# A change to a kernel

A Trainium2 kernel in Tile. Each change is traced through the code before it is run; then its result is given, and at the end why.

## The inputs

From the reference program:

~~~python
D_MODEL = 2048
BATCH = 1
SEQ = 512
DEPTH = 1
MEM_LEN = 256
NORM_EPS = 1e-6
DA_HEADS = 8
DA_QK_DIM = 64
DA_V_DIM = 2 * DA_QK_DIM
DA_WIDTH = DA_HEADS * DA_V_DIM
Q_BLOCK = 128
HG_HEADS = 8
HG_DK = 128
HG_DV = 128
HG_WIDTH = HG_HEADS * HG_DV
HG_CHUNK = 64
MIX_WIDTH = DA_WIDTH + HG_WIDTH
DA_Q_COLS = DA_HEADS * 2 * DA_QK_DIM
DA_K_COLS = DA_HEADS * 2 * DA_QK_DIM
DA_V_COLS = DA_WIDTH
HG_KEY_COLS = HG_HEADS * HG_DK
HG_VAL_COLS = HG_HEADS * HG_DV
IN_SIZES = (DA_Q_COLS, DA_K_COLS, DA_V_COLS, HG_KEY_COLS, HG_KEY_COLS, HG_VAL_COLS, HG_VAL_COLS)
IN_COLS = sum(IN_SIZES)
IN_SPLITS = tuple(int(v) for v in np.cumsum(IN_SIZES)[:-1])
REL_BUCKETS = 32
REL_MAX_DIST = 128
CX_HEADS = 4
CX_HEAD_DIM = 128
CX_WIDTH = CX_HEADS * CX_HEAD_DIM
FFN_HIDDEN = ((8 * D_MODEL // 3 + 255) // 256) * 256
kernel_name = "hymba_style_diffattn_hgrn2_hybrid"
_drawn_inputs = setup_inputs
def setup_inputs(seed: int = 0) -> dict:
    key = jax.random.key(seed)
    ks = jax.random.split(key, 24)
    def w(k, shape, fan_in):
        return jax.random.normal(k, shape, jnp.float32) * fan_in ** -0.5
    def gain(k, shape):
        return 1.0 + 0.02 * jax.random.normal(k, shape, jnp.float32)
    return {
        "x": jax.random.normal(ks[0], (BATCH, SEQ, D_MODEL), jnp.float32),
        "mem": jax.random.normal(ks[1], (BATCH, MEM_LEN, D_MODEL), jnp.float32),
        "w_in": w(ks[2], (DEPTH, D_MODEL, IN_COLS), D_MODEL),
        "w_out": w(ks[3], (DEPTH, MIX_WIDTH, D_MODEL), MIX_WIDTH),
        "w_cq": w(ks[4], (DEPTH, D_MODEL, CX_WIDTH), D_MODEL),
        "w_ckv": w(ks[5], (DEPTH, D_MODEL, 2 * CX_WIDTH), D_MODEL),
        "w_co": w(ks[6], (DEPTH, CX_WIDTH, D_MODEL), CX_WIDTH),
        "w_ffn_in": w(ks[7], (DEPTH, D_MODEL, 2 * FFN_HIDDEN), D_MODEL),
        "w_ffn_out": w(ks[8], (DEPTH, FFN_HIDDEN, D_MODEL), FFN_HIDDEN),
        "mix_pre_g": gain(ks[9], (DEPTH, D_MODEL)),
        "mix_post_g": gain(ks[10], (DEPTH, D_MODEL)),
        "cross_pre_g": gain(ks[11], (DEPTH, D_MODEL)),
        "cross_post_g": gain(ks[12], (DEPTH, D_MODEL)),
        "mem_norm_g": gain(ks[13], (DEPTH, D_MODEL)),
        "ffn_pre_g": gain(ks[14], (DEPTH, D_MODEL)),
        "ffn_post_g": gain(ks[15], (DEPTH, D_MODEL)),
        "da_subln_g": gain(ks[16], (DEPTH, DA_V_DIM)),
        "hg_onorm_g": gain(ks[17], (DEPTH, HG_DV)),
        "lambda_q1": 0.1 * jax.random.normal(ks[18], (DEPTH, DA_QK_DIM), jnp.float32),
        "lambda_k1": 0.1 * jax.random.normal(ks[19], (DEPTH, DA_QK_DIM), jnp.float32),
        "lambda_q2": 0.1 * jax.random.normal(ks[20], (DEPTH, DA_QK_DIM), jnp.float32),
        "lambda_k2": 0.1 * jax.random.normal(ks[21], (DEPTH, DA_QK_DIM), jnp.float32),
        "hg_lb_logits": 0.5 * jax.random.normal(ks[22], (DEPTH, HG_KEY_COLS), jnp.float32),
        "rel_bias": 0.1 * jax.random.normal(ks[23], (REL_BUCKETS, DA_HEADS), jnp.float32),
    }
def setup_inputs(seed=0):
    import zlib
    import numpy as np
    out = dict(_drawn_inputs(seed))
    spreads = {}
    factors = {'mix_post_g': 3.597,
     'cross_pre_g': 4.543,
     'cross_post_g': 13.967,
     'mem_norm_g': 2.948,
     'ffn_pre_g': 10.896,
     'ffn_post_g': 22.075,
     'da_subln_g': 4.352,
     'hg_onorm_g': 6.153}
    for name, (base, spread) in spreads.items():
        noise = np.random.default_rng([zlib.crc32(name.encode()), seed]).standard_normal(out[name].shape)
        drawn = base * np.exp(spread * noise) if base else spread * noise
        out[name] = __import__('jax').numpy.asarray(drawn.astype(out[name].dtype))
    for name, factor in factors.items():
        out[name] = (out[name] * factor).astype(out[name].dtype)
    return out
~~~

## The kernel

This version passes the check below. Parts that the changes do not touch are left out, as marked.

~~~python
import itertools
import math
from contextlib import ExitStack
import numpy as np
import concourse.bass as bass
import concourse.tile as tile
from concourse import mybir
from concourse.masks import make_identity
F32 = mybir.dt.float32
F32R = mybir.dt.float32r
U8 = mybir.dt.uint8
I8 = mybir.dt.int8
U32 = mybir.dt.uint32
AF = mybir.ActivationFunctionType
ALU = mybir.AluOpType
AX = mybir.AxisListType
PSUM = bass.MemoryType.PSUM
DRAM = bass.MemoryType.DRAM
P = 128
S = 512
D = 2048
NT = S // P
NK = D // P
NH = 8
MEM = 256
CXH = 4
FH = 5632
NHID = FH // P
EPS = 1e-6
LAM_INIT = 0.8 - 0.6 * math.exp(-0.0)
DA_SCALE = 64 ** -0.5
CX_SCALE = 128 ** -0.5
NEG = -1e30
FLOOR = 2.0 ** -60
LN_FLOOR = 60.0 * math.log(2.0)
LEVELS = (64, 32, 16, 8, 4, 2)
HS = LEVELS + (1,)
R_QDA, R_KDA, R_VDA, R_F, R_QHG, R_I, R_G = (1024 * i for i in range(7))
C_HGON, C_DASUB, C_LB, C_LAM = 0, 1, 2, 10
NCOL = 10
G_MIXPRE, G_CXPRE, G_MEM, G_FFNPRE = range(4)
G_MIXPOST, G_CXPOST, G_FFNPOST = range(3)
CHUNK = [tuple(512 * c + P * j for j in range(4)) for c in range(4)]
NHALF = 2
NRES = 7
GROUPS = (9, 9, 8, 8, 8, 2)
def unit_plan():
    plan = []
    def a_form(w, col):
        plan.extend(("A", w, (col,), u) for u in range(2))
    def b_form(w, cols, kts):
        kts = tuple(kts)
        plan.extend(("B", w, tuple(cols), kts[i:i + 2]) for i in range(0, len(kts), 2))
    for h in range(NH):
        if h % 2 == 0:
            b_form("w_in", [r + hh * P for hh in (h, h + 1) for r in (R_VDA, R_I)], list(range(NK)))
        for r in (R_F, R_G, R_QDA, R_KDA, R_QHG):
            a_form("w_in", r + h * P)
    pairs = [k for h in range(NH) for k in (h, NH + h)]
    for c in range(4):
        b_form("w_out", CHUNK[c], pairs[:14])
    for half in range(2):
        for c in range(4):
            b_form("w_out", CHUNK[c], pairs[14:])
    for h in range(CXH):
        a_form("w_ckv", h * P)
    b_form("w_ckv", [512 + P * j for j in range(4)], list(range(NK)))
    for h in range(CXH):
        a_form("w_cq", h * P)
    for kts in ((0, 1), (2, 3)):
        for c in range(4):
            b_form("w_co", CHUNK[c], kts)
    for c in range(4):
        b_form("w_co", CHUNK[c], range(4))
    def ffn_in(t):
        a_form("w_ffn_in", t * P)
        a_form("w_ffn_in", FH + t * P)
    def ffn_out(t0, n):
        for c in range(4):
            b_form("w_ffn_out", CHUNK[c], range(t0, t0 + n))
    for half in range(2):
        for t in range(NHALF):
            ffn_in(t)
    t = 0
    for g, n in enumerate(GROUPS):
        first = True
        for i in range(n):
            if t + i >= NHALF:
                ffn_in(t + i)
            if first and g > 0 and g < len(GROUPS) - 1:
                ffn_out(t - GROUPS[g - 1], GROUPS[g - 1])
            first = False
        t += n
    ffn_out(t - GROUPS[-1] - GROUPS[-2], GROUPS[-2])
    ffn_out(t - GROUPS[-1], GROUPS[-1])
    return plan
def pack_weights(plan, ws):
    out = np.zeros((len(plan), P, 1024), np.float32)
    for i, (kind, w, cols, k) in enumerate(plan):
        src = ws[w]
        if kind == "A":
            blk = src[1024 * k:1024 * (k + 1), cols[0]:cols[0] + P]
            out[i] = blk.reshape(8, P, P).transpose(1, 0, 2).reshape(P, 1024)
        else:
            v = out[i].reshape(P, 2, 4, P)
            for a, kt in enumerate(k):
# ... lines 107 to 109 left out
def bucket_matrix():
    m = np.zeros((33, 384), np.float32)
    for u in range(384):
# ... lines 113 to 116 left out
        if dist < 16:
            b = dist
        else:
            b = min(16 + int(np.float32(np.log(np.float32(dist) / np.float32(16.0)))
                             / np.float32(math.log(8.0)) * np.float32(16.0)), 31)
# ... lines 122 to 124 left out
def level_masks():
    s = np.arange(P)[:, None]
    out = []
    for H in HS:
        t = np.arange(P).reshape(-1, 2, H)[:, 1, :].reshape(-1)
        out.append(np.tile((s // (2 * H) == t // (2 * H)) & (s % (2 * H) < H), (1, NT)))
    return np.concatenate(out, axis=1).astype(np.float32)
class Build:
    LA = 2
    def __init__(self, tc, io, plan):
        self.tc, self.nc, self.io, self.plan = tc, tc.nc, io, plan
        self.pos = 0
        self.extra = set(range(3, NRES)) | {len(plan) - 1}
        self.loaded = 0
        self.ready = {}
        self.hid = {}
        self.ahead = 100
        self.ease = False
        self.raw = {}
    def _load(self, i):
        if i < len(self.plan) and i not in self.raw:
            t = self.wraw.tile([P, 1024], F32, tag="raw", name=f"raw{i}")
            self.nc.sync.dma_start(t, self.io["w"][i])
            self.raw[i] = t
    def _split(self, i):
        if i < len(self.plan) and i not in self.ready:
            self._load(i)
            raw = self.raw.pop(i)
            pool = self.wextra if i in self.extra else self.wsp
            hi = pool.tile([P, 1024], F32R, tag="hi", name=f"hi{i}")
            lo = pool.tile([P, 1024], F32R, tag="lo", name=f"lo{i}")
            with self.tc.high_priority(self.ahead):
                self.nc.scalar.copy(hi, raw)
                eng = self.nc.gpsimd if self.ease and i % 3 == 2 else self.nc.vector
                eng.tensor_sub(lo, raw, hi.bitcast(F32))
            self.ready[i] = (hi, lo)
    def unit(self, want):
        i = self.pos
        assert self.plan[i] == want, (i, self.plan[i], want)
        self.pos += 1
        for j in range(i, i + self.LA + 1):
            self._split(j)
        for j in range(i + self.LA + 1, i + self.LA + 3):
            self._load(j)
        return self.ready.pop(i)
    def mm3(self, out, ah, al, bh, bl, start, stop):
        mm = self.nc.tensor.matmul
        mm(out, ah, bh, start=start, stop=False)
        mm(out, ah, bl, start=False, stop=False)
        mm(out, al, bh, start=False, stop=stop)
    def a_form(self, w, col, hTh, hTl, n=S, t0=0, tick=None):
        ps = self.psA.tile([P, 512], F32, tag="a", name="psa")
        for u in range(2):
# ... lines 178 to 180 left out
            for k in range(8):
                kt = 8 * u + k
                xh = hTh[kt // 4][:, kt % 4, t0:t0 + n]
                xl = hTl[kt // 4][:, kt % 4, t0:t0 + n]
                self.mm3(ps[:, :n], hi[:, k, :], lo[:, k, :], xh, xl, kt == 0, kt == NK - 1)
                if tick and k % 2 and (n > 256 or k % 4 == 3):
                    tick()
        return ps
    def b_form(self, w, cols, kts, xT, ntok=NT, tok0=0, tick=None):
        ps = [self.psA.tile([P, 512], F32, tag="a", name="psb4") for _ in range(ntok)]
        n = len(kts)
        for u in range(0, n, 2):
            two = tuple(kts[u:u + 2])
            hi, lo = self.unit(("B", w, tuple(cols), two))
            last = u + 2 >= n
            order = [(a, t) for a in range(len(two)) for t in range(ntok)]
            if last:
                order = [(a, t) for t in range(ntok) for a in range(len(two))]
            for a, t in order:
                i = u + a
                xh, xl = xT(i, tok0 + t)
                wh, wl = hi[:, 512 * a:512 * a + 512], lo[:, 512 * a:512 * a + 512]
                self.mm3(ps[t], xh, xl, wh, wl, i == 0, i == n - 1)
                if tick and order.index((a, t)) % 2:
                    tick()
        return ps
    def psb(self, name="psb"):
        return self.psB.tile([P, 512], F32, tag="b", name=name)
    def rsqrt_mean(self, ss, n, cols=1, out=None):
        v = self.small.tile([P, 4], F32, tag="rs", name="rs")
        self.nc.vector.tensor_scalar(v[:, :cols], ss, 1.0 / n, EPS, op0=ALU.mult, op1=ALU.add)
        r = self.small.tile([P, 4], F32, tag="rr", name="rr") if out is None else out
        self.nc.gpsimd.tensor_tensor(r[:, :cols], v[:, :cols], self.mhalf[:, :cols], op=ALU.pow)
        return r
    def to_hT(self, t, rows, gain, hTh, hTl, js, pool):
        nc = self.nc
        gcol = self.gcols[:, gain * NK:(gain + 1) * NK]
        for j in js:
            ps = self.psb("pst")
            for k in range(4):
                nc.tensor.transpose(ps[:, k * P:(k + 1) * P], rows[j][:, k * P:(k + 1) * P], self.ident)
            hn = pool.tile([P, 4, P], F32, tag="hn", name="hn", bufs=3)
            nc.vector.tensor_mul(hn, ps.rearrange("p (k t) -> p k t", t=P),
                                 gcol[:, 4 * j:4 * j + 4].unsqueeze(2).broadcast_to([P, 4, P]))
            dh = hTh[j][:, :, t * P:(t + 1) * P]
            nc.scalar.copy(dh, hn)
            eng = nc.gpsimd if j % 2 else nc.vector
            eng.tensor_sub(hTl[j][:, :, t * P:(t + 1) * P], hn, dh.bitcast(F32))
    def ht_tiles(self, n=S):
        h = [self.ht.tile([P, 4, 512], F32R, tag=f"h{j}", name=f"hTh{j}") for j in range(4)]
        l = [self.ht.tile([P, 4, 512], F32R, tag=f"l{j}", name=f"hTl{j}") for j in range(4)]
        return h, l
    def gain(self, pool, row):
        g = pool.tile([P, D], F32, tag="g", name=f"gain{row}")
        self.nc.sync.dma_start(g, self.io["gains"][row:row + 1, :].broadcast_to([P, D]))
        return g
    def load_rows(self, pool, src, t, tag="x"):
        out = []
        for c in range(4):
            x = pool.tile([P, 512], F32, tag=tag, name="xr")
            self.nc.sync.dma_start(x, src[t * P:(t + 1) * P, 512 * c:512 * c + 512])
            out.append(x)
        return out
    def row_rstd(self, rows, pool, out=None, both=False):
        nc = self.nc
        ss = self.small.tile([P, 4], F32, tag="ss", name="ss")
        for c in range(4):
            junk = pool.tile([P, 512], F32, tag="hn", name="junk", bufs=3)
            if both and c % 2:
                nc.vector.scalar_tensor_tensor(junk, rows[c], 1.0, rows[c], op0=ALU.mult, op1=ALU.mult,
                                               accum_out=ss[:, c:c + 1])
            else:
                nc.scalar.activation(junk, rows[c], AF.Square, accum_out=ss[:, c:c + 1])
        st = self.small.tile([P, 1], F32, tag="st", name="st")
        nc.vector.reduce_sum(st, ss, axis=AX.X)
        return self.rsqrt_mean(st, D, out=out)[:, 0:1]
    def pre_norm(self, t, rows, gain, hT, rn, pool):
        nc = self.nc
        self.to_hT(t, rows, gain, *hT, range(2), pool)
        yield
        self.to_hT(t, rows, gain, *hT, range(2, 4), pool)
        yield
        r = self.row_rstd(rows, pool, rn[0][:, t:t + 1])
        yield
        dg = self.diagp.tile([P, P], F32, tag="diag", name="diag")
        nc.vector.tensor_scalar(dg, self.ident, r, None, op0=ALU.mult)
        ps = self.psb("psn")
        nc.tensor.matmul(ps[:, :P], self.ones, dg, start=True, stop=True)
        nc.scalar.copy(rn[1][:, t * P:(t + 1) * P], ps[:, :P])
        yield
    def post_norm(self, t, rows, g, res, pool, dst):
        nc = self.nc
        xr = self.load_rows(pool, res, t) if pool is not None else res
        r = self.row_rstd(rows, pool or self.tailp)
        for c in range(4):
            nc.gpsimd.tensor_mul(rows[c], rows[c], g[:, 512 * c:512 * c + 512])
        yield
        for c in range(4):
            nc.vector.scalar_tensor_tensor(rows[c], rows[c], r, xr[c], op0=ALU.mult, op1=ALU.add)
            nc.sync.dma_start(dst[t * P:(t + 1) * P, 512 * c:512 * c + 512], rows[c])
    def chains(self, ts, rows, gpost, gpre, res, dst, hT, pool):
        def one(t):
            yield from self.post_norm(t, rows[t], gpost, res, pool, dst)
            yield from self.pre_norm(t, rows[t], gpre, hT, self.rn, pool)
        return self.in_turn(*(one(t) for t in ts))
    @staticmethod
    def ticker(gen, n=1, every=1):
        calls = itertools.count()
        def tick():
            if next(calls) % every == 0:
                for _ in range(n):
                    next(gen, None)
        return tick
    def constants(self, const, c1, scr):
        nc, io = self.nc, self.io
        cols = const.tile([P, NCOL], F32, name="cols")
        nc.sync.dma_start(cols, io["cols"])
        self.g_on = cols[:, C_HGON:C_HGON + 1]
        self.g_da = const.tile([P, 1], F32, name="g_da")
        nc.vector.tensor_scalar(self.g_da, cols[:, C_DASUB:C_DASUB + 1], 1.0 - LAM_INIT, None, op0=ALU.mult)
        lg = cols[:, C_LB:C_LB + NH]
        mx = scr.tile([P, NH], F32, name="lbmx")
        nc.vector.tensor_copy(mx, lg)
        ex = scr.tile([P, NH], F32, name="lbex")
        nc.vector.tensor_sub(ex, lg, mx)
        nc.scalar.activation(ex, ex, AF.Exp)
        rc = scr.tile([P, NH], F32, name="lbrc")
        nc.vector.reciprocal(rc, ex)
        p0 = scr.tile([P, NH], F32, name="lbp")
        nc.vector.tensor_mul(p0, ex, rc)
        self.lb = const.tile([P, NH], F32, name="lb")
        nc.vector.tensor_sub(self.lb, p0, p0)
        self.lb1 = const.tile([P, NH], F32, name="lb1")
        nc.vector.tensor_scalar(self.lb1, self.lb, -1.0, 1.0, op0=ALU.mult, op1=ALU.add)
        lam = scr.tile([P, 4, 64], F32, name="lamv")
        nc.sync.dma_start(lam, io["lams"].unsqueeze(0).broadcast_to([P, 4, 64]))
        lp = scr.tile([P, 2, 64], F32, name="lamp")
        nc.vector.tensor_mul(lp, lam[:, 0:4:2, :], lam[:, 1:4:2, :])
        ls = scr.tile([P, 2], F32, name="lams")
        nc.vector.reduce_sum(ls, lp, axis=AX.X)
        nc.scalar.activation(ls, ls, AF.Exp)
        self.nlam = const.tile([P, 1], F32, name="nlam")
        nc.vector.tensor_sub(self.nlam, ls[:, 1:2], ls[:, 0:1])
        nc.vector.tensor_scalar(self.nlam, self.nlam, 1.0, -LAM_INIT, op0=ALU.mult, op1=ALU.add)
        masks = c1.tile([P, 256 * len(HS)], U8, name="masks")
        for i in range(4):
            n = min(512, masks.shape[-1] - 512 * i)
            mf = self.acc.tile([P, 512], F32, tag="acc", name="mf")
            nc.sync.dma_start(mf[:, :n], io["masks"][:, 512 * i:512 * i + n])
            nc.vector.tensor_copy(masks[:, 512 * i:512 * i + n], mf[:, :n])
        self.masks = {H: masks[:, 256 * i:256 * (i + 1)] for i, H in enumerate(HS)}
    def bias_rows(self, scr, dram):
        nc, io = self.nc, self.io
        rb = scr.tile([33, NH], F32, name="rb")
        nc.vector.memset(rb[32:33, :], 1.0)
        nc.sync.dma_start(rb[0:32, :], io["rel_bias"])
        oh = scr.tile([33, 384], F32, name="oh")
        nc.sync.dma_start(oh, io["onehot"])
        ps = self.psb("psr")
        nc.tensor.matmul(ps[:NH, :384], rb, oh, start=True, stop=True)
        rt = scr.tile([NH, 384], F32, name="rt")
        nc.vector.tensor_copy(rt, ps[:NH, :384])
        self.rdram = dram.tile([NH, P, 384], F32, name="rdram")
        nc.sync.dma_start(self.rdram, rt.unsqueeze(1).broadcast_to([NH, P, 384]))
    def start(self, const, c1, scr, xs, dram):
        nc = self.nc
        rows = [self.load_rows(self.acc, self.io["x"], 0, "acc")]
        nc.scalar.preload_act_table_set("natural_log_exp_and_others")
        self.gcols = const.tile([P, 4 * NK], F32, name="gcols")
        nc.sync.dma_start(self.gcols, self.io["gcols"])
        self.ident = const.tile([P, P], F32, name="ident")
        make_identity(nc, self.ident)
        self.mhalf = const.tile([P, 4], F32, name="mhalf")
        nc.gpsimd.memset(self.mhalf, -0.5)
        self.ones = const.tile([P, P], F32, name="ones")
        nc.gpsimd.memset(self.ones, 1.0)
        self.rn = const.tile([P, NT], F32, name="rcol"), const.tile([P, S], F32, name="rrow")
        self._load(0)
        rows.append(self.load_rows(self.acc, self.io["x"], 1, "acc"))
        hTh, hTl = self.hT = self.ht_tiles()
        cols = [r + hh * P for hh in (0, 1) for r in (R_VDA, R_I)]
        self.vi = []
# ... lines 363 to 365 left out
        def part(t, ks):
            for i in ks:
                hi, lo = us[i // 2]
                sl = slice(512 * (i % 2), 512 * (i % 2) + 512)
                self.mm3(pss[t], hTh[i // 4][:, i % 4, t * P:(t + 1) * P], hTl[i // 4][:, i % 4, t * P:(t + 1) * P],
                         hi[:, sl], lo[:, sl], i == 0, i == NK - 1)
        for t in range(NT):
            if t >= 2:
                rows.append(self.load_rows(self.acc, self.io["x"], t, "acc"))
            norm = self.pre_norm(t, rows[t], G_MIXPRE, self.hT, self.rn, xs)
            next(norm)
            next(norm)
# ... lines 378 to 380 left out
            pss.append(self.psA.tile([P, 512], F32, tag="a", name="psv"))
# ... lines 382 to 386 left out
        for t in range(NT):
            part(t, range(2 * NRES, NK))
            v = self.vip.tile([P, 512], F32, tag="vi", name="vi")
# ... lines 390 to 394 left out
    def projections(self, h, hTh, hTl, tick):
        nc, at, R = self.nc, self.at, self.rn[1]
        if h % 2 == 0 and h:
# ... lines 398 to 402 left out
            for t in range(NT):
                v = self.vip.tile([P, 512], F32, tag="vi", name="vi")
# ... lines 405 to 408 left out
        z = at.tile([P, 2, S], F32, tag="z", name="z")
        ps = self.a_form("w_in", R_F + h * P, hTh, hTl, tick=tick)
        nc.vector.tensor_mul(z[:, 0, :], ps, R)
        ps = self.a_form("w_in", R_G + h * P, hTh, hTl, tick=tick)
        nc.vector.tensor_mul(z[:, 1, :], ps, R)
        r["z"] = z
        HALF = (slice(0, 64), slice(64, 128))
        qs = at.tile([P, 2, S], F32R, tag="qda", name="qda")
        ps = self.a_form("w_in", R_QDA + h * P, hTh, hTl, tick=tick)
        y = self.acc.tile([P, S], F32, tag="acc", name="qy")
        nc.vector.scalar_tensor_tensor(y, ps, DA_SCALE, R, op0=ALU.mult, op1=ALU.mult)
# ... lines 420 to 422 left out
        ks = at.tile([P, 2, S], F32R, tag="kda", name="kda")
        kl = at.tile([P, S], F32R, tag="kdl", name="kdl")
        ps = self.a_form("w_in", R_KDA + h * P, hTh, hTl, tick=tick)
        y = self.acc.tile([P, S], F32, tag="acc", name="ky")
# ... lines 427 to 432 left out
        qh = at.tile([P, S], F32, tag="qhg", name="qhg", bufs=2)
        ps = self.a_form("w_in", R_QHG + h * P, hTh, hTl, tick=tick)
# ... lines 435 to 437 left out
    def store_cat(self, h, which, make):
        nc = self.nc
        if h < NH - 1:
            c = self.acc.tile([P, 512], F32, tag="acc", name=f"cat{h}{which}")
            make(c)
            self.cat[(h, which)] = c
        else:
            c = self.at.tile([P, 512], F32, tag="M", name=f"cat{h}{which}")
            make(c)
            dh, dl = self.cat_dst(h, which)
            nc.scalar.copy(dh, c)
            nc.vector.tensor_sub(dl, c, dh.bitcast(F32))
    @staticmethod
    def in_turn(*gens):
        gens = list(gens)
        while gens:
            for g in list(gens):
                if next(g, "end") == "end":
                    gens.remove(g)
            yield
    def diff_attention(self, h, r):
        nc, at, small, vv = self.nc, self.at, self.small, r["v"]
        T = at.tile([P, 256], F32, tag="T", name="T")
# ... lines 461 to 464 left out
        oda = at.tile([P, NT, P], F32, tag="o", name="oda")
        sm = small.tile([P, 2, NT], F32, tag="sm", name="sm")
        ssd = small.tile([P, NT], F32, tag="ssd", name="ssd")
        for qt in range(NT):
# ... lines 469 to 471 left out
            for m in range(2):
# ... lines 473 to 477 left out
                nm = small.tile([P, 1], F32, tag="nm", name="nm")
                nc.vector.reduce_max(nm, ps[:, :w], axis=AX.X, negate=True)
                p = at.tile([P, 512], F32, tag="p", name="p", bufs=3)
# ... lines 481 to 486 left out
            cf = small.tile([P, 1], F32, tag="cf", name="cf")
# ... lines 488 to 494 left out
            aT = at.tile([P, 512], F32, tag="aT", name="aT")
# ... lines 496 to 502 left out
        r0 = small.tile([P, NT], F32, tag="r0", name="r0")
# ... lines 504 to 518 left out
    def recurrence(self, h, r):
        nc, at, small = self.nc, self.at, self.small
        z, qh, ii = r["z"], r["qh"], r["i"]
        A = at.tile([P, 2, S], F32, tag="A", name="A")
# ... lines 523 to 531 left out
        kk = at.tile([P, S], F32, tag="kk", name="kk")
        nc.vector.tensor_scalar(kk, f, -1.0, 1.0, op0=ALU.mult, op1=ALU.add)
        yield
        b = at.tile([P, S], F32, tag="b", name="b")
        lf = at.tile([P, S], F32, tag="M", name="lf")
        nc.vector.tensor_scalar(lf, f, FLOOR, None, op0=ALU.max)
        nc.scalar.activation(lf, lf, AF.Ln)
        zm = at.tile([P, S], F32, tag="M", name="zm")
# ... lines 540 to 545 left out
        AT = at.tile([P, NT, P], F32, tag="AT", name="AT")
        nc.gpsimd.memset(AT, 0.0)
        qk = at.tile([P, S], F32, tag="M", name="qk")
        nc.gpsimd.tensor_mul(qk, qh, kk)
        def tl(x, H):
            return x.rearrange("p (n two h) -> p n two h", two=2, h=H)
        def add_level(H, lhs, rhs):
            ps = self.psb("psl")
            for t in range(NT):
                nc.tensor.matmul(ps[:, 64 * t:64 * t + 64], lhs[:, t * P:(t + 1) * P], rhs(t), start=True, stop=True)
            nc.vector.copy_predicated(tl(AT.rearrange("p t s -> p (t s)"), H)[:, :, 1, :],
                                      self.masks[H].rearrange("p (n h) -> p n h", h=H),
                                      ps[:, :256].rearrange("p (n h) -> p n h", h=H))
        yield
        for H in LEVELS:
            M = at.tile([P, S], F32, tag="M", name="M")
# ... lines 562 to 571 left out
            if H == LEVELS[0]:
                qf = at.tile([P, S], F32, tag="qe", name="qf")[:, :256]
# ... lines 574 to 578 left out
                dg = small.tile([P, NT], F32, tag="dg", name="dg")
# ... lines 580 to 582 left out
        kd = at.tile([P, S], F32, tag="M", name="kd")
# ... lines 584 to 590 left out
        kdT = at.tile([P, S], F32, tag="M", name="kdT")
        nc.scalar.copy(kdT[:, :3 * P], pst[:, :3 * P])
        eb = at.tile([P, S], F32, tag="qe", name="eb")
# ... lines 594 to 599 left out
        St = at.tile([P, 3, P], F32, tag="S", name="St")
# ... lines 601 to 607 left out
        og = at.tile([P, NT, P], F32, tag="og", name="og")
        ssg = small.tile([P, NT], F32, tag="ssd", name="ssg")
        for t in range(NT):
# ... lines 611 to 615 left out
            sq = at.tile([P, P], F32, tag="sq", name="sq")
# ... lines 617 to 624 left out
        for t in range(NT):
            nc.tensor.transpose(pst[:, t * P:(t + 1) * P], og[:, t, :], self.ident)
        self.store_cat(h, 1, lambda dst: nc.vector.scalar_tensor_tensor(
            dst, pst, self.g_on, sg, op0=ALU.mult, op1=ALU.mult))
        yield
    def run(self):
        with ExitStack() as st:
            tc = self.tc
            pool = lambda name, bufs=1, **k: st.enter_context(tc.tile_pool(name=name, bufs=bufs, **k))
            const = pool("const")
            dram = pool("dram", space=DRAM)
            self.small = pool("small", 4)
            self.diagp = pool("diag", 2)
            self.wraw = pool("wraw", 3)
# ... lines 639 to 644 left out
            self.x1d = dram.tile([S, D], F32, name="x1d")
            self.x2d = dram.tile([S, D], F32, name="x2d")
            with tc.tile_pool(name="c1", bufs=1) as c1, tc.tile_pool(name="vi", bufs=8) as self.vip:
                with tc.tile_pool(name="scr", bufs=1) as scr, tc.tile_pool(name="xs", bufs=2) as xs, \
                        tc.tile_pool(name="wx", bufs=NRES - 3) as self.wextra:
                    self.start(const, c1, scr, xs, dram)
                with tc.tile_pool(name="at", bufs=1) as at:
# ... lines 652 to 656 left out
    def phase1(self):
        nc = self.nc
        hTh, hTl = self.hT
        bg = iter(())
        for h in range(NH):
            tick = self.ticker(bg, 1, 2 if h % 2 else 3)
            r = self.projections(h, hTh, hTl, tick)
            for _ in bg:
                pass
            bg = self.in_turn(self.recurrence(h, r), self.diff_attention(h, r))
        cth, ctl = self.ht_tiles()
        self.cat_dst = lambda h, w: (cth[(2 * h + w) // 4][:, (2 * h + w) % 4, :],
                                     ctl[(2 * h + w) // 4][:, (2 * h + w) % 4, :])
        for h in range(NH - 1):
            for w in range(2):
                dh, dl = self.cat_dst(h, w)
                c = self.cat.pop((h, w))
                nc.scalar.copy(dh, c)
                nc.vector.tensor_sub(dl, c, dh.bitcast(F32))
        self.ct = lambda i, t: (cth[i // 4][:, i % 4, t * P:(t + 1) * P], ctl[i // 4][:, i % 4, t * P:(t + 1) * P])
        self.rows = [[None] * 4 for _ in range(NT)]
        self.pairs = [k for h in range(NH) for k in (h, NH + h)]
        self.out_pass(range(2), self.ticker(bg))
        for _ in bg:
            pass
    def out_pass(self, chunks, tick):
        nc = self.nc
        for c in chunks:
            ps = self.b_form("w_out", CHUNK[c], self.pairs[:14], self.ct, tick=tick)
            for t in range(NT):
                a = self.acc.tile([P, 512], F32, tag="acc", name="mixed")
                nc.scalar.copy(a, ps[t])
                self.rows[t][c] = a
    def cross(self):
        nc, tc, io = self.nc, self.tc, self.io
        with ExitStack() as st:
            pool = lambda name, bufs=1: st.enter_context(tc.tile_pool(name=name, bufs=bufs))
            cx = pool("cx")
            kT = [cx.tile([P, MEM], F32, name=f"ckT{h}") for h in range(CXH)]
            vm = [cx.tile([P, 512], F32, name=f"cv{m}") for m in range(2)]
            rm = cx.tile([P, 2], F32, name="rmcol"), cx.tile([P, MEM], F32, name="rmrow")
            gp = pool("gp", 1)
            xp = pool("xp", 4)
            with tc.tile_pool(name="mp", bufs=1) as mp:
                mh = [mp.tile([P, 4, MEM], F32R, name=f"mh{j}") for j in range(4)]
                ml = [mp.tile([P, 4, MEM], F32R, name=f"ml{j}") for j in range(4)]
                bg = itertools.chain.from_iterable(
                    self.pre_norm(t, self.load_rows(xp, io["mem"], t), G_MEM, (mh, ml), rm, xp) for t in range(2))
                self.out_pass(range(2, 4), self.ticker(bg, 1, 4))
                for _ in bg:
                    pass
                gpost = self.gain(gp, G_MIXPOST)
                tick, todo = None, []
                self.ease = True
                for half in range(2):
                    for c in range(4):
                        ps = self.b_form("w_out", CHUNK[c], self.pairs[14:], lambda i, t: self.ct(14 + i, t),
                                         ntok=2, tok0=2 * half, tick=tick)
                        for i in range(2):
                            r = self.rows[2 * half + i][c]
                            with tc.high_priority(300):
                                nc.vector.tensor_add(r, r, ps[i])
                    if half == 0:
                        hT = self.ht_tiles()
                    gen = self.chains((2 * half, 2 * half + 1), self.rows, gpost, G_CXPRE, io["x"], self.x1d, hT, xp)
                    todo = itertools.chain(todo, gen)
                    tick = self.ticker(todo, 1, 2)
                for h in range(CXH):
                    ps = self.a_form("w_ckv", h * P, mh, ml, n=MEM, tick=tick)
                    nc.vector.tensor_mul(kT[h], ps[:, :MEM], rm[1])
                ps = self.b_form("w_ckv", [512 + P * j for j in range(4)], list(range(NK)),
                                 lambda i, t: (mh[i // 4][:, i % 4, t * P:(t + 1) * P],
                                               ml[i // 4][:, i % 4, t * P:(t + 1) * P]), ntok=2, tick=tick)
                for _ in todo:
                    pass
                self.ease = False
                for m in range(2):
                    nc.scalar.mul(vm[m], ps[m], rm[0][:, m:m + 1])
            ca = pool("ca")
            oTh = [ca.tile([P, S], F32R, name=f"coh{h}") for h in range(CXH)]
            oTl = [ca.tile([P, S], F32R, name=f"col{h}") for h in range(CXH)]
            def attend(h, qx):
                pT = ca.tile([P, 2, S], F32, tag="pT", name="pT")
                pp = []
                for u in range(2):
# ... lines 742 to 745 left out
                    nm = self.small.tile([P, 2], F32, tag="cnm", name="nm")
                    nc.vector.reduce_max(nm, ps, axis=AX.X, negate=True)
                    p = ca.tile([P, 2, MEM], F32, tag="cp", name="cp", bufs=2)
                    sm = self.small.tile([P, 2], F32, tag="csm", name="csm")
                    for i in range(2):
                        nc.scalar.activation(p[:, i, :], ps[:, i, :], AF.Exp, bias=nm[:, i:i + 1],
                                             accum_out=sm[:, i:i + 1])
                    rc = self.small.tile([P, 2], F32, tag="crc", name="crc")
                    nc.vector.reciprocal(rc, sm)
                    for i in range(2):
                        nc.vector.tensor_scalar(p[:, i, :], p[:, i, :], rc[:, i:i + 1], None, op0=ALU.mult)
                    pp.append(p)
                yield
                for u in range(2):
                    pst = self.psb("pct")
# ... lines 761 to 764 left out
                    nc.vector.tensor_copy(pT[:, :, 2 * u * P:2 * (u + 1) * P], pst.rearrange("p (m t) -> p m t", m=2))
                    yield
                po = self.psb("pco")
                for m in range(2):
                    nc.tensor.matmul(po, vm[m][:, h * P:(h + 1) * P], pT[:, m, :], start=m == 0, stop=m == 1)
                nc.scalar.copy(oTh[h], po)
                nc.vector.tensor_sub(oTl[h], po, oTh[h].bitcast(F32))
                yield
            bg = iter(())
            for h in range(CXH):
                ps = self.a_form("w_cq", h * P, *hT, tick=self.ticker(bg))
                for _ in bg:
                    pass
                qx = ca.tile([P, S], F32, tag="qx", name="qx", bufs=2)
                nc.vector.scalar_tensor_tensor(qx, ps, CX_SCALE, self.rn[1], op0=ALU.mult, op1=ALU.mult)
                bg = attend(h, qx)
            gpost = self.gain(gp, G_CXPOST)
            ox = lambda i, t: (oTh[i][:, t * P:(t + 1) * P], oTl[i][:, t * P:(t + 1) * P])
            rows = [[self.acc.tile([P, 512], F32, tag="acc", name="co") for _ in range(4)] for _ in range(NT)]
            hT = self.ht_tiles()
            chains = lambda ts: self.chains(ts, rows, gpost, G_FFNPRE, self.x1d, self.x2d, hT, xp)
            self.ease = True
            for kts in ((0, 1), (2, 3)):
                for c in range(4):
                    ps = self.b_form("w_co", CHUNK[c], kts, lambda i, t: ox(kts[i], t), ntok=2,
                                     tick=self.ticker(bg))
                    for i in range(2):
                        if kts[0] == 0:
                            nc.scalar.copy(rows[i][c], ps[i])
                        else:
                            nc.vector.tensor_add(rows[i][c], rows[i][c], ps[i])
                for _ in bg:
                    pass
            bg = chains((0, 1))
            for c in range(4):
                ps = self.b_form("w_co", CHUNK[c], list(range(4)), ox, ntok=2, tok0=2, tick=self.ticker(bg))
                for i in range(2):
                    nc.scalar.copy(rows[2 + i][c], ps[i])
            for _ in bg:
                pass
            bg = chains((2, 3))
            self.hT = hT
            self.hT = hT
            tick = self.ticker(bg)
            for t in range(NHALF):
                self.hid[t] = [self.acc.tile([P, 512], F32R, tag="acc", name=f"hid{t}") for _ in range(2)]
            for t0 in (0, 256):
                for t in range(NHALF):
                    self.ffn_in(t, t0, 256, xp, tick)
                for _ in bg:
                    pass
            self.ease = False
    def ffn_in(self, t, t0, n, pool, tick=None):
        nc = self.nc
        pg = self.a_form("w_ffn_in", t * P, *self.hT, n=n, t0=t0, tick=tick)
        pu = self.a_form("w_ffn_in", FH + t * P, *self.hT, n=n, t0=t0, tick=tick)
        R = self.rn[1][:, t0:t0 + n]
        s = pool.tile([P, 512], F32, tag="silu", name="silu", bufs=2)
        u = pool.tile([P, 512], F32, tag="up", name="up", bufs=1)
# ... lines 824 to 827 left out
        hh, hl = (v[:, t0:t0 + n] for v in self.hid[t])
        nc.scalar.copy(hh, s[:, :n])
        nc.vector.tensor_sub(hl, s[:, :n], hh.bitcast(F32))
    def ffn(self):
        nc, tc, io = self.nc, self.tc, self.io
        with ExitStack() as st:
            pool = lambda name, bufs=1: st.enter_context(tc.tile_pool(name=name, bufs=bufs))
# ... lines 835 to 837 left out
            self.wextra = pool("wlast", 1)
            self.tailp = pool("tail", 1)
            hid = self.hid
            rows = [[None] * 4 for _ in range(NT)]
            def ffn_in(t):
                hid[t] = [hp.tile([P, 512], F32R, tag=tag, name=f"{tag}{t}") for tag in ("hh", "hl")]
                self.ffn_in(t, 0, S, sp)
            def ffn_out(t0, n, first):
                kts = list(range(t0, t0 + n))
                x = lambda i, t: tuple(v[:, t * P:(t + 1) * P] for v in hid[kts[i]])
                for c in range(4):
                    ps = self.b_form_in(self.psB, "w_ffn_out", CHUNK[c], kts, x)
                    for t in range(NT):
                        if first:
                            rows[t][c] = self.acc.tile([P, 512], F32, tag="acc", name="fo")
                            nc.vector.tensor_copy(rows[t][c], ps[t])
                        else:
                            nc.vector.tensor_add(rows[t][c], rows[t][c], ps[t])
            t = 0
            for g, n in enumerate(GROUPS):
                for i in range(n):
                    if t + i >= NHALF:
                        ffn_in(t + i)
                    if i == 0 and 0 < g < len(GROUPS) - 1:
                        ffn_out(t - GROUPS[g - 1], GROUPS[g - 1], g == 1)
                t += n
            ffn_out(t - GROUPS[-1] - GROUPS[-2], GROUPS[-2], False)
            g = self.gain(gp, G_FFNPOST)
            x2 = []
            for i in range(NT):
                v = self.ht.tile([P, 4, 512], F32, tag=f"h{i}", name="x2r")
                nc.sync.dma_start(v.rearrange("p c n -> p (c n)"), self.x2d[i * P:(i + 1) * P, :])
                x2.append([v[:, c, :] for c in range(4)])
            kts = (t - 2, t - 1)
            us = [self.unit(("B", "w_ffn_out", CHUNK[c], kts)) for c in range(4)]
            for t in range(NT):
                for c in range(4):
                    hi, lo = us[c]
                    ps = self.psB.tile([P, 512], F32, tag="b", name="psf")
                    for a in range(2):
                        xh, xl = (v[:, t * P:(t + 1) * P] for v in hid[kts[a]])
                        self.mm3(ps, xh, xl, hi[:, 512 * a:512 * a + 512], lo[:, 512 * a:512 * a + 512],
                                 a == 0, a == 1)
                    nc.vector.tensor_add(rows[t][c], rows[t][c], ps)
                for _ in self.post_norm(t, rows[t], g, x2[t], None, io["out"]):
                    pass
    def b_form_in(self, psp, w, cols, kts, xT):
        keep, self.psA = self.psA, _Retag(psp, "b")
        try:
            return self.b_form(w, cols, kts, xT)
        finally:
            self.psA = keep
class _Retag:
    def __init__(self, pool, tag):
        self.pool, self.tag = pool, tag
    def tile(self, shape, dt, tag=None, name=None):
        return self.pool.tile(shape, dt, tag=self.tag, name=name)
class tc_at:
    BUFS = {"M": 3}
    def __init__(self, pool):
        self.pool = pool
    def tile(self, shape, dt, tag, name, bufs=None):
        return self.pool.tile(shape, dt, tag=tag, name=name, bufs=bufs or self.BUFS.get(tag, 1))
_W = ("w_in", "w_out", "w_cq", "w_ckv", "w_co", "w_ffn_in", "w_ffn_out")
_GPRE = ("mix_pre_g", "cross_pre_g", "mem_norm_g", "ffn_pre_g")
_GPOST = ("mix_post_g", "cross_post_g", "ffn_post_g")
_L = ("lambda_q1", "lambda_k1", "lambda_q2", "lambda_k2")
def kernel(**inputs):
    import concourse.bacc as bacc
    from concourse.bass_utils import run_bass_kernel_spmd
    a = {k: np.ascontiguousarray(np.asarray(v)) for k, v in inputs.items()}
    plan = unit_plan()
# ... lines 910 to 921 left out
    }
    nc = bacc.Bacc("TRN2", target_bir_lowering=False, num_devices=1)
    io = {k: nc.dram_tensor(f"in_{k}", v.shape, mybir.dt.from_np(v.dtype), kind="ExternalInput").ap()
          for k, v in arrays.items()}
    io["out"] = nc.dram_tensor("out_0", (S, D), F32, kind="ExternalOutput").ap()
    with tile.TileContext(nc) as tc:
        Build(tc, io, plan).run()
    r = run_bass_kernel_spmd(nc, [{f"in_{k}": v for k, v in arrays.items()}], core_ids=[0])
    return r.results[0]["out_0"].reshape(1, S, D)
~~~

## The check

Each version is built for the chip and then run in the instruction-level simulator with its race detector on. The run must end, and the outputs must be finite and agree with the reference within bounds. A version can fail by a data race, a semaphore race, a deadlock, NaN or inf, wrong values, a read of memory that it has not written, or a refusal by the build. The simulator fills memory that was never written with NaN and refuses most reads of bytes that still belong to an earlier tile. Tile gives a tile its slot at its first write; tiles of one tag take their slots in the order in which the code first writes them, while other ready work may be reordered; a deadlock over slots is found when the kernel is built. The race detector takes semaphore waits and drains, with what follows from them, as order. Queue order serves between TensorE's matmuls and transposes, except in the row-tile case below; on another engine it does not order a compute instruction's write after an earlier compute instruction's read, whatever the distance. It also counts as data races, when nothing orders them, two engines on one PSUM bank and 32-partition quadrant, reads included; two matmuls from different row tiles of one tiling mode into one bank and quadrant; and two Pool instructions in which different Q7 cores both read or both write the same 16 partitions, the cores being counted from each operand's start partition. A wait on an engine's compute instruction covers its earlier compute instructions. Most reads of SBUF or PSUM bytes last written under another tensor's name are refused, padding included.

## Change 1, to the kernel above

~~~diff
--- before.py
+++ after.py
@@ -41,7 +41,7 @@
 G_MIXPRE, G_CXPRE, G_MEM, G_FFNPRE = range(4)
 G_MIXPOST, G_CXPOST, G_FFNPOST = range(3)
 CHUNK = [tuple(512 * c + P * j for j in range(4)) for c in range(4)]
-NHALF = 2
+NHALF = 3
 NRES = 7
 GROUPS = (9, 9, 8, 8, 8, 2)
 def unit_plan():
~~~

### Trace

1. The diff has one hunk: `NHALF = 2` becomes 3. It alters three things. In `unit_plan`, the count of early `ffn_in` pairs changes. In `cross`, the loops over `range(NHALF)` allocate `self.hid[t]`, two [128,512] F32R tiles of tag `acc` per t. In `ffn`, the tests `t + i >= NHALF` change. The `acc` tag therefore carries six hidden tiles instead of four, at 2 KiB per partition each. No shape, mask or semaphore is named.

2. Does the plan still match the consumer? The plan emits, for each of two halves, t = 0, 1, 2, with two A units for each of two column sets. `cross` runs `for t0 in (0, 256)` over t = 0..2 and `ffn_in` calls `a_form` twice, the same order. Group 0 then starts at t = 3 in both places, and `ffn_out` follows the first tile of group 1 in both. The plan grows by 4 units. `self.extra` uses `len(plan) - 1`, so the last unit still goes to `wlast`. The assert in `unit` holds.

3. Is hidden tile 2 complete before it is read? `hh, hl = (v[:, t0:t0 + n] for v in self.hid[t])` writes columns 0..255 at t0 = 0 and 256..511 at t0 = 256, for t = 2 as for 0 and 1. All 512 columns are written under the tile's own name; `ffn` only creates `hp` tiles for t >= 3. With one tile fewer in group 0, `hp` pressure falls.

4. Are there slots in `cross`? The bufs of `acc` are in left-out lines of `run`. The printed code needs at least 16: the `mixed` rows for 4 tokens by 4 chunks are all live before the last w_out adds. At the hid allocation, `rows` of t = 0, 1 (8 tiles) have been through `chains((0, 1))`, which was drained. Rows 2 and 3 hold 8. Six hid tiles fit in the 8 free slots of a 16-slot tag, so this place closes.

5. Are there slots in `ffn`? The first call is `ffn_out(0, 9, True)`. Each chunk c runs `b_form_in` over kts 0..8 and then, per t, allocates `fo` under `acc` and does `nc.vector.tensor_copy(rows[t][c], ps[t])`. The `fo` tiles live to the end. The acc hid tiles are read by every chunk, so they are released only after the matmuls of c = 3.
   With 16 slots before the change: 4 hid, then 4 + 4 + 4 `fo` gives 16 after c = 2. The c = 3 matmuls finish, hid frees 4, and the last four `fo` take them. It is an exact fit.
   After: 6 hid, c = 0 gives 10, c = 1 gives 14, c = 2 places t = 0 and 1 at 16. The copy for t = 2 needs a seventeenth slot, which only the end of c = 3's reads of hid can supply.

6. Can c = 3 run ahead of that copy? PSUM has 8 banks, as the Trainium skill's PSUM page states. `b_form` with ntok = 4 holds four `psA` tiles at once, and through `_Retag` four `psB` tiles, since each unit but the last runs all four tokens before the accumulation ends. So each pool has at least 4 banks and, with 8 in total, exactly 4. Chunk 3's ps[0] and ps[1] take the banks freed by the two copies done. Its ps[2] needs the bank that c = 2's ps[2] holds until the blocked copy. Unit (0, 1) of c = 3 already writes ps[2], so the matmuls into ps[2] wait there, and hid, which they read, is never released. The cycle is: copy, acc slot, hid release, c = 3 matmul, psB bank, copy.

7. Could `acc` be larger? 17 slots still block at c = 2, t = 3; 18 would escape. Rough space in phase 1: ht 64 KiB, wraw 12, wsp about 24 (three units of hi and lo), at tiles about 51, vi 16, constants and masks about 6, acc 32 at 16 slots; that is near 205 of about 208 usable KiB. Eighteen slots would take roughly 209. This sum is approximate because some lines are left out, but it points to 16.

8. Other places: the shifted `i % 3` choice only moves `lo` subtractions between Pool and Vector on SBUF tiles, which both may access; Tile supplies the waits. No new race follows.

9. Weighing: the plan and data are consistent; the one fault is the slot cycle in the first `ffn_out`, certain for 16 or 17 `acc` slots and found when the kernel is built. The unseen `bufs` leaves some doubt. Forecast: deadlock.

Verdict before the run: it deadlocks (chance of passing: 12 in 100).

### Result

The version deadlocked.

~~~text
DeadlockException: Deadlock detected!
Tile x2r_18776 (needed by I-18777, InstDMACopy from kernel.py::869) is waiting for a slot of tag 'h0' of pool 'ht' (bufs=1); all of that tag's slots are held by hTh0_9089.
Tile x2r_18778 (needed by I-18779, InstDMACopy from kernel.py::869) is waiting for a slot of tag 'h1' of pool 'ht' (bufs=1); all of that tag's slots are held by hTh1_9090.
Tile x2r_18780 (needed by I-18781, InstDMACopy from kernel.py::869) is waiting for a slot of tag 'h2' of pool 'ht' (bufs=1); all of that tag's slots are held by hTh2_9091.
Tile x2r_18782 (needed by I-18783, InstDMACopy from kernel.py::869) is waiting for a slot of tag 'h3' of pool 'ht' (bufs=1); all of that tag's slots are held by hTh3_9092.
Tile fo_12012 (needed by I-12013, InstTensorCopy from kernel.py::853) is waiting for a slot of tag 'acc' of pool 'acc' (bufs=16); all of that tag's slots are held by fo_11708, fo_11710, fo_11712, fo_11714, fo_11858, fo_11860, fo_11862, fo_11864, fo_12008, fo_12010, hid0_9657, hid0_9658, hid1_9659, hid1_9660, hid2_9661, hid2_9662.
Tile hi258_12050 (needed by I-12052, InstTensorCopy from kernel.py::157) is waiting for a slot of tag 'hi' of pool 'wsp' (bufs=3); all of that tag's slots are held by hi255_11960, hi256_11990, hi257_12020.
Tile psb4_12018 (needed by I-12032, InstMatmult from kernel.py::172) is waiting for a slot of tag 'b' of pool 'psB' (bufs=4); all of that tag's slots are held by psb4_11868, psb4_11869, psb4_12016, psb4_12017.
Tile raw261_12084 (needed by I-12085, InstDMACopy from kernel.py::147) is waiting for a slot of tag 'raw' of pool 'wraw' (bufs=3); all of that tag's slots are held by raw258_11994, raw259_12024, raw260_12054.
If the tiles on a line above must be live at the same time, raise bufs= for their tag or give some of them another tag.
  line 927, in kernel: with tile.TileContext(nc) as tc:
~~~

## Trying a fix

Steps 5 and 6 found it: fo_12012 waits on acc (bufs=16), held by ten fo and hid0 to hid2's six, while psb4_12018 waits on psB (bufs=4). A repair must return hid2's two slots before chunk 2; copying it into hp does that.

~~~diff
--- before.py
+++ after.py
@@ -839,4 +839,9 @@
             self.tailp = pool("tail", 1)
             hid = self.hid
+            for t in range(2, NHALF):
+                held = hid[t]
+                hid[t] = [hp.tile([P, 512], F32R, tag=tag, name=f"{tag}{t}") for tag in ("hh", "hl")]
+                for dst, src in zip(hid[t], held):
+                    nc.scalar.copy(dst, src.bitcast(F32))
             rows = [[None] * 4 for _ in range(NT)]
             def ffn_in(t):
~~~

After the copies acc holds 4 hidden tiles plus 12 fo, exactly 16, so chunk 3 can finish. In hp, tiles 2 to 9 make 8 per tag, and group 1 already needs 9 live at once, so its unseen bufs should suffice. No pool grows. Copying values already rounded to F32R should change nothing. The remaining risk is the left-out pool lines or a fault that the deadlock hid; both look small. Chance of passing: 88 in 100.

The patched version passed the check.

The run confirms that three early hidden tiles build and agree with the reference; it was not made on a chip. The patch cures the fault and keeps `NHALF = 3`, at the price of two added copies. "A repair must return hid2's two slots" is too strong: moving tile 0 or 1, or two more `acc` slots if space allows, would serve by count. The left-out `bufs` of `hp` was inferred; the run bears out only that it suffices.

## Why change 1 failed

A tile waits until a slot of its tag is released, a rule that the message itself shows. It becomes a deadlock when the release needs a later instruction that itself waits on the blocked one. Before the change, four hidden tiles and the twelve `fo` of chunks 0 to 2 fitted exactly, so chunk 3 could run and free the slots for its own four.

On a chip. The build stops while the instructions are being ordered, so no program exists and nothing reaches a chip.

The trace in hindsight. The forecast was right, and steps 5 and 6 decided it. Recounting agrees that the plan grows by 8 - 4 = 4 units. Steps 5 to 7 inferred the left-out bufs of `acc` and `psB`, and the message settles both as inferred. The patched version bears out that the plan, the data and the placement in `cross` hold at `NHALF = 3`, as steps 2 to 4 say. Step 7's claims that 17 slots would still block and 18 would escape were not run, though the arithmetic holds.

To carry over. When a constant raises the number of long-lived tiles in a shared tag, count that tag's slots through the loop that reads them while allocating its results, and check whether the read that frees a slot needs anything that the blocked instruction holds back, here a PSUM bank.
